# Stick-breaking attention: score banks kept across stages, and the per-head schedule

A Trainium2 kernel in raw Bass, reviewed for correctness before it was run.

## The reference

~~~python
import jax, jax.numpy as jnp
from jax import lax
import numpy as np
import jax
import jax.numpy as jnp
D_MODEL = 2048
BATCH = 1
SEQ = 256
DEPTH = 1
N_META = 16
SB_HEADS = 8
SB_HEAD_DIM = D_MODEL // 16
SB_WIDTH = SB_HEADS * SB_HEAD_DIM
POOL_WINDOWS = (2, 4, 8, 16)
POOL_GROUPS = len(POOL_WINDOWS)
POOL_WIDTH = D_MODEL // 2
POOL_GROUP_DIM = POOL_WIDTH // POOL_GROUPS
Q_BLOCK = 128
RMS_EPS = 1e-6
IN_SIZES = (SB_WIDTH, SB_WIDTH, SB_WIDTH, SB_WIDTH, POOL_WIDTH, POOL_WIDTH, D_MODEL, D_MODEL)
IN_COLS = sum(IN_SIZES)
def rmsnorm(x, gain):
    xf = x.astype(jnp.float32)
    y = xf * lax.rsqrt(jnp.mean(xf * xf, axis=-1, keepdims=True) + RMS_EPS)
    return (y * gain.astype(jnp.float32)).astype(x.dtype)
def stick_breaking_block(q_blk, k_pre, v_pre, q0):
    nq = q_blk.shape[1]
    nk = k_pre.shape[1]
    z = jnp.einsum('bqhd,bkhd->bhqk', q_blk.astype(jnp.float32), k_pre.astype(jnp.float32)) * (SB_HEAD_DIM ** -0.5)
    qpos = q0 + jnp.arange(nq)
    kpos = jnp.arange(nk)
    causal = kpos[None, :] < qpos[:, None]
    log_1m_beta = jnp.where(causal, jax.nn.log_sigmoid(-z), 0.0)
    between = lax.cumsum(log_1m_beta, axis=3, reverse=True) - log_1m_beta
    a = jnp.where(causal, jnp.exp(jax.nn.log_sigmoid(z) + between), 0.0)
    o = jnp.einsum('bhqk,bkhd->bqhd', a, v_pre.astype(jnp.float32))
    return o
def stick_breaking_attention(q, k, v):
    L = q.shape[1]
    bounds = [(0, N_META)] + [(s, min(s + Q_BLOCK, L)) for s in range(N_META, L, Q_BLOCK)]
    outs = [stick_breaking_block(q[:, s:e], k[:, :e], v[:, :e], s) for (s, e) in bounds]
    return jnp.concatenate(outs, axis=1)
def multiscale_pool(u):
    L = u.shape[1]
    wmax = max(POOL_WINDOWS)
    c = jnp.cumsum(jnp.pad(u, ((0, 0), (wmax, 0), (0, 0))), axis=1)
    steps = jnp.arange(1, L + 1, dtype=jnp.float32)[None, :, None]
    outs = []
    for g, w in enumerate(POOL_WINDOWS):
        sl = slice(g * POOL_GROUP_DIM, (g + 1) * POOL_GROUP_DIM)
        win_sum = c[:, wmax:, sl] - c[:, wmax - w:wmax - w + L, sl]
        cnt = jnp.minimum(steps, float(w))
        outs.append(win_sum / cnt - u[:, :, sl])
    return jnp.stack(outs, axis=2)
def hybrid_layer(x, gain, w_in, pool_w, pool_scale, w_attn_up, w_pool_up, w_out):
    B, L, _ = x.shape
    h = rmsnorm(x, gain)
    zin = h @ w_in.astype(h.dtype)
    cuts = np.cumsum(IN_SIZES)[:-1].tolist()
    q, k, v, g_attn, u, g_pool, m_attn, m_pool = jnp.split(zin, cuts, axis=-1)
    q = q.reshape(B, L, SB_HEADS, SB_HEAD_DIM)
    k = k.reshape(B, L, SB_HEADS, SB_HEAD_DIM)
    v = v.reshape(B, L, SB_HEADS, SB_HEAD_DIM)
    o_attn = stick_breaking_attention(q, k, v).reshape(B, L, SB_WIDTH)
    o_attn = (o_attn * jax.nn.silu(g_attn.astype(jnp.float32))).astype(x.dtype)
    y_attn = o_attn @ w_attn_up.astype(x.dtype)
    pooled = multiscale_pool(u.astype(jnp.float32))
    mixed = jnp.einsum('blgc,gcd->blgd', pooled, pool_w.astype(jnp.float32)).reshape(B, L, POOL_WIDTH)
    o_pool = (mixed * pool_scale.astype(jnp.float32) * jax.nn.silu(g_pool.astype(jnp.float32))).astype(x.dtype)
    y_pool = o_pool @ w_pool_up.astype(x.dtype)
    merged = jax.nn.sigmoid(m_attn) * y_attn + jax.nn.sigmoid(m_pool) * y_pool
    return x + merged @ w_out.astype(x.dtype)
def first_inputs(seed: int = 0) -> dict:
    key = jax.random.key(seed)
    ks = jax.random.split(key, 10)
    f32 = jnp.float32
    x = jax.random.normal(ks[0], (BATCH, SEQ, D_MODEL), f32)
    meta_tokens = jax.random.normal(ks[1], (N_META, D_MODEL), f32)
    norm_gain = 1.0 + 0.02 * jax.random.normal(ks[2], (DEPTH, D_MODEL), f32)
    w_in = jax.random.normal(ks[3], (DEPTH, D_MODEL, IN_COLS), f32) * D_MODEL ** -0.5
    pool_w = jax.random.normal(ks[4], (DEPTH, POOL_GROUPS, POOL_GROUP_DIM, POOL_GROUP_DIM), f32) * POOL_GROUP_DIM ** -0.5
    pool_scale = 1.0 + 0.1 * jax.random.normal(ks[5], (DEPTH, POOL_WIDTH), f32)
    w_attn_up = jax.random.normal(ks[6], (DEPTH, SB_WIDTH, D_MODEL), f32) * SB_WIDTH ** -0.5
    w_pool_up = jax.random.normal(ks[7], (DEPTH, POOL_WIDTH, D_MODEL), f32) * POOL_WIDTH ** -0.5
    w_out = jax.random.normal(ks[8], (DEPTH, D_MODEL, D_MODEL), f32) * D_MODEL ** -0.5
    final_gain = 1.0 + 0.02 * jax.random.normal(ks[9], (D_MODEL,), f32)
    return {"x": x, "meta_tokens": meta_tokens, "norm_gain": norm_gain, "w_in": w_in,
            "pool_w": pool_w, "pool_scale": pool_scale, "w_attn_up": w_attn_up,
            "w_pool_up": w_pool_up, "w_out": w_out, "final_gain": final_gain}
def first_block(x, meta_tokens, norm_gain, w_in, pool_w, pool_scale, w_attn_up, w_pool_up, w_out, final_gain):
    B = x.shape[0]
    meta = jnp.broadcast_to(meta_tokens.astype(x.dtype)[None], (B, N_META, x.shape[2]))
    hs = jnp.concatenate([meta, x], axis=1)
    for layer in range(DEPTH):
        hs = hybrid_layer(hs, norm_gain[layer], w_in[layer], pool_w[layer], pool_scale[layer],
                          w_attn_up[layer], w_pool_up[layer], w_out[layer])
    return rmsnorm(hs, final_gain)[:, N_META:]
CHUNK = 64
RET_HEADS = 8
RET_DK = D_MODEL // 16
RET_DV = D_MODEL // RET_HEADS
GDN_HEADS = 16
GDN_DK = D_MODEL // GDN_HEADS
GDN_DV = D_MODEL // GDN_HEADS
CONV_K = 4
XATTN_HEADS = 4
XATTN_DH = D_MODEL // XATTN_HEADS
MEM_TOKENS = 256
D_FF = 4 * D_MODEL
ROPE_THETA = 10000.0
NORM_EPS = 1e-6
GDN_QKV = 2 * GDN_HEADS * GDN_DK + GDN_HEADS * GDN_DV
IN_SPLITS = (RET_HEADS * RET_DK, RET_HEADS * RET_DK, RET_HEADS * RET_DV, RET_HEADS * RET_DV,
             GDN_QKV, GDN_HEADS, GDN_HEADS, GDN_HEADS * GDN_DV, D_MODEL, D_MODEL)
IN_WIDTH = sum(IN_SPLITS)
def rms_norm(x, g):
    xf = x.astype(jnp.float32)
    y = xf * lax.rsqrt(jnp.mean(xf * xf, axis=-1, keepdims=True) + NORM_EPS)
    return (y * g.astype(jnp.float32)).astype(x.dtype)
def l2_normalize(t):
    return t * lax.rsqrt(jnp.sum(t * t, axis=-1, keepdims=True) + 1e-6)
def rope(t, positions):
    d = t.shape[-1]
    inv_freq = 1.0 / (ROPE_THETA ** (jnp.arange(0, d, 2, dtype=jnp.float32) / d))
    ang = positions.astype(jnp.float32)[..., None] * inv_freq
    cos = jnp.cos(ang)[:, :, None, :]
    sin = jnp.sin(ang)[:, :, None, :]
    t1, t2 = t[..., : d // 2], t[..., d // 2:]
    return jnp.concatenate([t1 * cos - t2 * sin, t1 * sin + t2 * cos], axis=-1)
def to_chunks(t):
    b, s, h, d = t.shape
    return t.reshape(b, s // CHUNK, CHUNK, h, d).transpose(1, 0, 3, 2, 4)
def from_chunks(t):
    n, b, h, c, d = t.shape
    return t.transpose(1, 0, 3, 2, 4).reshape(b, n * c, h, d)
def causal_conv(t, w):
    c = t.shape[-1]
    return lax.conv_general_dilated(
        t, w.astype(t.dtype)[:, None, :], window_strides=(1,),
        padding=[(CONV_K - 1, 0)], dimension_numbers=("NWC", "WIO", "NWC"),
        feature_group_count=c)
def retention_chunked(q, k, v):
    b, _, h, dk = q.shape
    dv = v.shape[-1]
    idx = jnp.arange(CHUNK, dtype=jnp.float32)
    log_gamma = jnp.log1p(-jnp.exp2(-5.0 - jnp.arange(RET_HEADS, dtype=jnp.float32)))
    intra_decay = jnp.exp(log_gamma[:, None, None] * jnp.abs(idx[:, None] - idx[None, :]))
    q_decay = jnp.exp(log_gamma[:, None] * (idx + 1.0))[:, :, None]
    k_decay = jnp.exp(log_gamma[:, None] * (CHUNK - 1.0 - idx))[:, :, None]
    chunk_decay = jnp.exp(log_gamma * CHUNK)[:, None, None]
    def step(state, xs):
        q_i, k_i, v_i = xs
        scores = jnp.einsum("bhid,bhjd->bhij", q_i, k_i) * intra_decay
        o = (jnp.einsum("bhij,bhje->bhie", scores, v_i)
             + jnp.einsum("bhid,bhde->bhie", q_i * q_decay, state))
        state = state * chunk_decay + jnp.einsum("bhjd,bhje->bhde", k_i * k_decay, v_i)
        return state, o
    s0 = jnp.zeros((b, h, dk, dv), jnp.float32)
    _, o = lax.scan(step, s0, (to_chunks(q), to_chunks(k), to_chunks(v)))
    return from_chunks(o)
def gated_delta_chunked(q, k, v, g, beta):
    b, _, h, dk = q.shape
    dv = v.shape[-1]
    qc, kc, vc = to_chunks(q), to_chunks(k), to_chunks(v)
    gc = to_chunks(g[..., None])[..., 0]
    bc = to_chunks(beta[..., None])
    cum_g = jnp.cumsum(gc, axis=-1)
    causal = jnp.tril(jnp.ones((CHUNK, CHUNK), dtype=bool))
    strict = jnp.tril(jnp.ones((CHUNK, CHUNK), dtype=bool), -1)
    decay = jnp.exp(jnp.where(causal, cum_g[..., :, None] - cum_g[..., None, :], -jnp.inf))
    kb = kc * bc
    eye = jnp.eye(CHUNK, dtype=jnp.float32)
    m = jnp.where(strict, jnp.einsum("nbhid,nbhjd->nbhij", kb, kc) * decay, 0.0)
    t = lax.linalg.triangular_solve(eye + m, jnp.broadcast_to(eye, m.shape),
                                    left_side=True, lower=True, unit_diagonal=True)
    u = t @ (vc * bc)
    w = t @ (kb * jnp.exp(cum_g)[..., None])
    qk = jnp.einsum("nbhid,nbhjd->nbhij", qc, kc) * decay
    def step(state, xs):
        q_i, k_i, u_i, w_i, g_i, qk_i = xs
        v_new = u_i - w_i @ state
        o = (q_i * jnp.exp(g_i)[..., None]) @ state + qk_i @ v_new
        g_last = g_i[..., -1:]
        state = (state * jnp.exp(g_last)[..., None]
                 + jnp.einsum("bhcd,bhce->bhde", k_i * jnp.exp(g_last - g_i)[..., None], v_new))
        return state, o
    s0 = jnp.zeros((b, h, dk, dv), jnp.float32)
    _, o = lax.scan(step, s0, (qc, kc, u, w, cum_g, qk))
    return from_chunks(o)
def hybrid_mixer(h, positions, w_in, conv_w, a_log, dt_bias, ret_gn_g, gdn_norm_g, w_out):
    f32 = jnp.float32
    b, s, _ = h.shape
    proj = h @ w_in
    (rq, rk, rv, rg, gqkv, ga, gb, gz, gate_a, gate_b) = jnp.split(
        proj, np.cumsum(IN_SPLITS)[:-1].tolist(), axis=-1)
    rq = rope(rq.astype(f32).reshape(b, s, RET_HEADS, RET_DK), positions)
    rk = rope(rk.astype(f32).reshape(b, s, RET_HEADS, RET_DK), positions) * (RET_DK ** -0.5)
    rv = rv.astype(f32).reshape(b, s, RET_HEADS, RET_DV)
    yr = retention_chunked(rq, rk, rv)
    mu = jnp.mean(yr, axis=-1, keepdims=True)
    var = jnp.mean(jnp.square(yr - mu), axis=-1, keepdims=True)
    yr = (yr - mu) * lax.rsqrt(var + 1e-5) * ret_gn_g.astype(f32).reshape(RET_HEADS, RET_DV)
    yr = jax.nn.silu(rg.astype(f32)) * yr.reshape(b, s, RET_HEADS * RET_DV)
    gqkv = jax.nn.silu(causal_conv(gqkv, conv_w)).astype(f32)
    gq, gk, gv = jnp.split(gqkv, [GDN_HEADS * GDN_DK, 2 * GDN_HEADS * GDN_DK], axis=-1)
    gq = l2_normalize(gq.reshape(b, s, GDN_HEADS, GDN_DK)) * (GDN_DK ** -0.5)
    gk = l2_normalize(gk.reshape(b, s, GDN_HEADS, GDN_DK))
    gv = gv.reshape(b, s, GDN_HEADS, GDN_DV)
    beta = jax.nn.sigmoid(gb.astype(f32))
    log_a = -jnp.exp(a_log.astype(f32)) * jax.nn.softplus(ga.astype(f32) + dt_bias.astype(f32))
    yg = gated_delta_chunked(gq, gk, gv, log_a, beta)
    yg = yg * lax.rsqrt(jnp.mean(yg * yg, axis=-1, keepdims=True) + NORM_EPS) * gdn_norm_g.astype(f32)
    yg = jax.nn.silu(gz.astype(f32)) * yg.reshape(b, s, GDN_HEADS * GDN_DV)
    merged = jax.nn.sigmoid(gate_a.astype(f32)) * yr + jax.nn.sigmoid(gate_b.astype(f32)) * yg
    return merged.astype(h.dtype) @ w_out
def cross_attention(h, mem_n, w_q, w_kv, w_o):
    f32 = jnp.float32
    b, s, _ = h.shape
    q = (h @ w_q).reshape(b, s, XATTN_HEADS, XATTN_DH).astype(f32)
    k, v = jnp.split(mem_n @ w_kv, 2, axis=-1)
    k = k.reshape(b, -1, XATTN_HEADS, XATTN_DH).astype(f32)
    v = v.reshape(b, -1, XATTN_HEADS, XATTN_DH).astype(f32)
    scores = jnp.einsum("bshd,bmhd->bhsm", q, k) * (XATTN_DH ** -0.5)
    p = jax.nn.softmax(scores, axis=-1)
    o = jnp.einsum("bhsm,bmhd->bshd", p, v).reshape(b, s, D_MODEL).astype(h.dtype)
    return o @ w_o
def second_inputs(seed: int = 0) -> dict:
    key = jax.random.key(seed)
    ks = jax.random.split(key, 24)
    f32 = jnp.float32
    def dense(k, shape, fan_in):
        return jax.random.normal(k, shape, f32) * (fan_in ** -0.5)
    def gain(k, shape):
        return 1.0 + 0.02 * jax.random.normal(k, shape, f32)
    dt = jnp.exp(jax.random.uniform(ks[5], (DEPTH, GDN_HEADS), f32)
                 * (jnp.log(0.1) - jnp.log(0.001)) + jnp.log(0.001))
    return {
        "x": jax.random.normal(ks[0], (BATCH, SEQ, D_MODEL), f32),
        "mem": jax.random.normal(ks[1], (BATCH, MEM_TOKENS, D_MODEL), f32),
        "positions": jnp.broadcast_to(jnp.arange(SEQ, dtype=jnp.int32), (BATCH, SEQ)),
        "norm_mix_g": gain(ks[2], (DEPTH, D_MODEL)),
        "w_in": dense(ks[3], (DEPTH, D_MODEL, IN_WIDTH), D_MODEL),
        "conv_w": dense(ks[4], (DEPTH, CONV_K, GDN_QKV), CONV_K),
        "gdn_a_log": jnp.log(jax.random.uniform(ks[6], (DEPTH, GDN_HEADS), f32, 1.0, 16.0)),
        "gdn_dt_bias": dt + jnp.log(-jnp.expm1(-dt)),
        "ret_gn_g": gain(ks[7], (DEPTH, RET_HEADS * RET_DV)),
        "gdn_norm_g": gain(ks[8], (DEPTH, GDN_DV)),
        "w_out": dense(ks[9], (DEPTH, D_MODEL, D_MODEL), D_MODEL),
        "norm_x_g": gain(ks[10], (DEPTH, D_MODEL)),
        "norm_mem_g": gain(ks[11], (DEPTH, D_MODEL)),
        "w_xq": dense(ks[12], (DEPTH, D_MODEL, D_MODEL), D_MODEL),
        "w_xkv": dense(ks[13], (DEPTH, D_MODEL, 2 * D_MODEL), D_MODEL),
        "w_xo": dense(ks[14], (DEPTH, D_MODEL, D_MODEL), D_MODEL),
        "norm_ffn_g": gain(ks[15], (DEPTH, D_MODEL)),
        "w_ff1": dense(ks[16], (DEPTH, D_MODEL, D_FF), D_MODEL),
        "w_ff2": dense(ks[17], (DEPTH, D_FF, D_MODEL), D_FF),
        "norm_final_g": gain(ks[18], (D_MODEL,)),
    }
def second_block(x, mem, positions, norm_mix_g, w_in, conv_w, gdn_a_log, gdn_dt_bias,
              ret_gn_g, gdn_norm_g, w_out, norm_x_g, norm_mem_g, w_xq, w_xkv, w_xo,
              norm_ffn_g, w_ff1, w_ff2, norm_final_g):
    for l in range(DEPTH):
        h = rms_norm(x, norm_mix_g[l])
        x = x + hybrid_mixer(h, positions, w_in[l], conv_w[l], gdn_a_log[l], gdn_dt_bias[l],
                             ret_gn_g[l], gdn_norm_g[l], w_out[l])
        h = rms_norm(x, norm_x_g[l])
        mem_n = rms_norm(mem, norm_mem_g[l])
        x = x + cross_attention(h, mem_n, w_xq[l], w_xkv[l], w_xo[l])
        h = rms_norm(x, norm_ffn_g[l])
        x = x + jnp.square(jax.nn.relu(h @ w_ff1[l])) @ w_ff2[l]
    return rms_norm(x, norm_final_g)
def setup_inputs(seed=0):
    out = dict(first_inputs(seed))
    for name, value in second_inputs(seed + 1).items():
        if name != "x":
            out[name + "_2"] = value
    return out
def reference(
    x, meta_tokens, norm_gain, w_in, pool_w, pool_scale, w_attn_up, w_pool_up, w_out,
    final_gain, mem_2, positions_2, norm_mix_g_2, w_in_2, conv_w_2, gdn_a_log_2, gdn_dt_bias_2,
    ret_gn_g_2, gdn_norm_g_2, w_out_2, norm_x_g_2, norm_mem_g_2, w_xq_2, w_xkv_2, w_xo_2,
    norm_ffn_g_2, w_ff1_2, w_ff2_2, norm_final_g_2,
):
    x = first_block(
        x, meta_tokens, norm_gain, w_in, pool_w, pool_scale, w_attn_up, w_pool_up, w_out,
        final_gain,
    )
    return second_block(
        x, mem_2, positions_2, norm_mix_g_2, w_in_2, conv_w_2, gdn_a_log_2, gdn_dt_bias_2,
        ret_gn_g_2, gdn_norm_g_2, w_out_2, norm_x_g_2, norm_mem_g_2, w_xq_2, w_xkv_2, w_xo_2,
        norm_ffn_g_2, w_ff1_2, w_ff2_2, norm_final_g_2,
    )
_drawn_inputs = setup_inputs
def setup_inputs(seed=0):
    import zlib
    import numpy as np
    out = dict(_drawn_inputs(seed))
    spreads = {}
    factors = {'norm_gain': 4.155,
     'norm_mix_g_2': 3.348,
     'ret_gn_g_2': 8.0,
     'gdn_norm_g_2': 8.0,
     'norm_x_g_2': 8.0,
     'norm_mem_g_2': 8.0,
     'norm_ffn_g_2': 13.912,
     'norm_final_g_2': 7.729}
    for name, (base, spread) in spreads.items():
        noise = np.random.default_rng([zlib.crc32(name.encode()), seed]).standard_normal(out[name].shape)
        drawn = base * np.exp(spread * noise) if base else spread * noise
        out[name] = jnp.asarray(drawn.astype(out[name].dtype))
    for name, factor in factors.items():
        out[name] = (out[name] * factor).astype(out[name].dtype)
    return out
~~~

## The kernel before

This version passed the check below.

Parts that the change does not touch are left out, as marked.

~~~python
import numpy as np
import concourse.bass as bass
from concourse import mybir
ALU = mybir.AluOpType
ACT = mybir.ActivationFunctionType
F32 = mybir.dt.float32
F32R = mybir.dt.float32r
I32 = mybir.dt.int32
P = P_ = 128
D = 2048
NT = 16
T = 256
META = 16
L = T + META
UNIT = 2048
PI = float(np.pi)
def pairs():
    out = []
    def add(tag, i, src, c0, nu=2, r0=0, kt=8, nc=256):
        out.append((tag, i, src, r0, c0, nu, kt, nc))
    for j in range(4):
        add("u", j, "w_in", 4096 + 256 * j)
# ... lines 23 to 68 left out
VEC = {}
# ... lines 70 to 73 left out
NVEC = sum(n for _, n in VEC.values())
CON = {}
# ... lines 76 to 79 left out
NCON = sum(n for _, n in CON.values())
# ... lines 81 to 111 left out
class Ring:
    def __init__(self, places):
        self.places, self.turn, self.freed, self.held = list(places), 0, {}, set()
    def take(self):
        while True:
            self.turn += 1
            p = self.places[self.turn % len(self.places)]
            if p not in self.held:
                return p, self.freed.get(p)
    def free(self, p, name, value):
        self.held.discard(p)
        self.freed[p] = (name, value)
class Plan:
# ... lines 125 to 133 left out
RAW, SPL = 3, 3
COLS = [(0, 256, 0), (256, 400, 112), (400, 416, 240)]
def make_plan():
    P = Plan()
# ... lines 138 to 174 left out
    waiting = []
    def pair(kind, tag, ready, evac, half=False, lazy=False, hooks={}, defer=False):
        t, idx, src, r0, c0, nu, kt, nc = order[done["pair"]]
        assert t == tag, (t, tag)
# ... lines 179 to 182 left out
        for k in range(nu):
            j = done["unit"]
            done["unit"] += 1
            lo_to(2 * (j + SPL - 1))
            hi_to(j + SPL)
            if (j, 0) in hooks:
                hooks[j, 0]()
            add("mm", (j, 0))
            if (j, 1) in hooks:
                hooks[j, 1]()
            if half:
                slot()
            lo_to(2 * (j + SPL) - 1)
            add("mm", (j, 1))
            if k == 0:
                while waiting:
                    waiting.pop()()
            if k == nu - 1:
                def read():
                    name, value = evac(tag, idx, bank, last)
                    main.free(bank, name, value)
                if defer:
                    waiting.append(read)
                else:
                    read()
            slot()
            if not (lazy and k == nu - 1):
                lo_to(2 * (j + SPL))
    def evac(stage, idx, b, full, by="ev", **more):
        s = 0 if stage in ("u", "k", "v", "gab", "res", "rv", "mk", "mv") else up("sum")
        return add(stage, idx, b=b, full=full, sum=s, ev=up(by), **more)
    def emptied(r):
        return ("sum", r["sum"]) if r["sum"] else ("ev", r["ev"])
    load = lambda n: add("load_hs", n)
    load(0)
    load_to(1)
    load(1)
    load(2)
    load_to(2)
    load(3)
    add("load_con", 0)
    load_to(3)
    for k in range(NT):
        add("a1", k, hi=up("a_hi"), lo=up("a_lo"))
        if k == 1:
            lo_to(2)
    lo_to(4)
    for j in range(8):
        add("sq0", j, sq=up("nrm_act"), s=up("nrm_vec") if j else 0)
    P.sum0 = up("nrm_vec")
    add("fold0", 0)
    phase1 = ("a_lo", [at["a1", k]["lo"] for k in range(NT)])
    def first_factor():
        b, f = side.take()
        r = add("r0", 0, b=b, bf=f, full=up("nrm_pe"), a=up("nrm_act", 2), r=up("nrm_vec", 4))
        side.free(b, "nrm_vec", r["r"] - 3)
    def load_rest():
        add("load_rest", 0)
    hooks = {(1, 1): first_factor, (6, 0): load_rest}
    def ev_u(tag, j, bs, full):
        r = evac("u", j, bs, full, pool=up("pooled"))
        return emptied(r)
    for j in range(4):
        pair("W", "u", phase1, ev_u, hooks=hooks)
    def ev_gp(tag, j, bs, full):
        t, f = tmp.take()
        r = evac("gp", j, bs, full, t=t, tf=f, sig=up("sig"), g=up("gated"))
        tmp.free(t, "gated", r["g"])
        return emptied(r)
    for j in range(4):
        pair("T", "gp", phase1, ev_gp)
    def g_mix():
        for g in range(4):
            b, bf = side.take()
            t, tf = tmp.take()
            r = add("mix", g, b=b, bf=bf, t=t, tf=tf, full=up("mix_pe"), x=up("mix_x"), hi=up("b_hi"), lo=up("b_lo"))
            side.free(b, "mix_x", r["x"])
            tmp.free(t, "b_lo", r["lo"])
            yield
    tasks.append(g_mix())
    def ev_plain(stage):
        def f(tag, j, bs, full):
            return emptied(evac(stage, j, bs, full))
        return f
    def ev_v(tag, j, bs, full):
        r = evac("v", j, bs, full)
        tasks.append(g_v(j))
        return emptied(r)
    def g_v(j):
        yield
        for m in range(2):
            b, bf = side.take()
            r = add("vtr", 2 * j + m, b=b, bf=bf, full=up("vtr_pe"), v=up("vtr_vec"))
            side.free(b, "vtr_vec", r["v"])
        yield
    add("pad_k", 0)
    for j in range(4):
        pair("T", "q", phase1, ev_plain("q"))
    for j in range(4):
        pair("W", "k", phase1, ev_plain("k"))
    drain()
    add("pad_v", 0)
    for j in range(4):
        pair("W", "v", phase1, ev_v)
    def g_att(h):
        b, bf = side.take()
        r = add("att_z", h, b=b, bf=bf, full=up("att_pe"), s=up("att_act", 3), sp=up("att_sp"), spc=up("att_pool", 3))
        side.free(b, "att_sp", r["sp"])
        yield
        yield
        b, bf = side.take()
        r = add("att_e", h, b=b, bf=bf, full=up("att_pe"), a=up("att_act"), ac=up("att_pool", 3))
        side.free(b, "att_act", r["a"])
        yield
        b, bf = side.take()
        r = add("att_o", h, b=b, bf=bf, full=up("att_pe"), o=up("att_out"))
        side.free(b, "att_out", r["o"])
        yield
    def g_heads():
        live, h = [], 0
        while h < 8 or live:
            if h < 8:
                live.append(g_att(h))
                h += 1
            for x in list(live):
                if next(x, "end") == "end":
                    live.remove(x)
            yield
    drain()
    tasks.append(g_heads())
    gate = {}
    def ev_gate(stage):
        def f(tag, j, bs, full):
            t, tf = tmp.take()
            gate[0] = t
            return emptied(evac(stage, j, bs, full, t=t, tf=tf, sig=up("sig")))
        return f
    def ev_pu(tag, j, bs, full):
        r = evac("pu", j, bs, full, t=gate[0])
        tmp.free(gate[0], "ev", r["ev"])
        return emptied(r)
    phase_b1 = ("b_lo", [at["mix", k // 2]["lo"] for k in range(8)])
    for j in range(8):
        pair("T", "mp", phase1, ev_gate("mp"))
        pair("T", "pu", phase_b1, ev_pu)
    drain()
    P.pu_end = done["unit"]
    def ev_ga(tag, j, bs, full):
        t, tf = tmp.take()
        t2, tf2 = tmp.take()
        r = evac("ga", j, bs, full, t=t, tf=tf, t2=t2, tf2=tf2, sig=up("sig"), x=up("ga_x", 2), hi=up("b_hi"), lo=up("b_lo"))
        tmp.free(t2, "ga_x", r["x"] - 1)
        tmp.free(t, "b_lo", r["lo"])
        return emptied(r)
    for j in range(4):
        pair("T", "ga", phase1, ev_ga)
    def ev_au(tag, j, bs, full):
        t2, tf2 = tmp.take()
        r = evac("au", j, bs, full, t=gate[0], t2=t2, tf2=tf2, m=up("merged"))
        tmp.free(gate[0], "ev", r["ev"])
        tmp.free(t2, "merged", r["m"])
        return emptied(r)
    phase_b2 = ("b_lo", [at["ga", k // 2]["lo"] for k in range(8)])
    for j in range(8):
        pair("T", "ma", phase1, ev_gate("ma"))
        if j == 7:
            P.h_end = done["unit"]
            for k in range(7):
                add("a2", k, hi=up("a_hi"), lo=up("a_lo"))
        pair("T", "au", phase_b2, ev_au)
    add("a2", 7, hi=up("a_hi"), lo=up("a_lo"))
    P.layer1 = P.n["a_lo"]
    phase2 = ("a_lo", [at["a2", k // 2]["lo"] for k in range(NT)])
    late = []
    def nrm(name, k, first, twice=False):
        t, tf = tmp.take() if not first else (None, None)
        r = add("nrm", (name, k), t=t, tf=tf, x=P.xlast.get(k), sq=up("nrm_act", 2 if twice else 1), s=0 if first else up("nrm_vec"))
        if not first:
            tmp.free(t, "nrm_vec", r["s"])
    begun = set()
    def nrm_add(names, k):
        for name in names:
            nrm(name, k, name not in begun, name == "n2")
            begun.add(name)
    def flush(names):
        while late:
            nrm_add(names, late.pop(0))
    P.xlast = {}
    def ev_res(stage, names):
        def f(tag, idx, bs, full):
            j = idx[1] if isinstance(idx, tuple) else idx
            r = evac("res", (stage, idx), bs, full, j=j, before=P.xlast.get(j))
            P.xlast[j] = r["ev"]
            if names:
                late.append(j)
                if 1 < len(late) and j < 7:
                    nrm_add(names, late.pop(0))
            return emptied(r)
        return f
    def fold(name):
        add("fold", name, s=up("nrm_vec"))
    def finish(name, by="row"):
        b, bf = side.take()
        r = add("fin", name, by=by, b=b, bf=bf, full=up("nrm_pe"), a=up("nrm_act", 2), r=up("nrm_vec", 4))
        side.free(b, "nrm_vec", r["r"] - 3)
    add("begin2", 0, g12=up("nrm_vec"))
    def g_trig():
        add("trig", 0, v=up("trig_vec", 5))
        yield
        add("trig", 1, v=up("trig_vec", 4), a=up("trig_act"))
        yield
        add("trig", 2, v=up("trig_vec", 4), a=up("trig_act"))
        yield
    def early(stage, res, last, keys):
        def f():
            for k in keys:
                add(stage, k, used=last, res=res, hi=up("a_hi"), lo=up("a_lo"))
        return {(last, 0): f}
    def hooks_for(j, stage, res, keys, nu=2):
        return early(stage, res, done["unit"] + nu - 1, keys) if j else {}
    for j in range(8):
        if j == 2:
            tasks.append(g_trig())
        pair("T", "wo", phase2, ev_res("wo", ("n1", "n2")), lazy=j == 7, hooks=hooks_for(j == 7, "a3", "wo", range(8)))
        if 3 <= j < 7:
            for m in range(2):
                k = 2 * (j - 3) + m
                nrm("nm", k, k == 0)
    drain()
    fold("nm")
# ... lines 413 to 468 left out
    def g_ret(h):
# ... lines 470 to 485 left out
        r = add("rav", h, b=(b0, b1), bf=(f0, f1), full=up("ret_pe"), v=up("ret_vec", 8), a=up("ret_act", 2))
        side.held.update((b0, b1))
        yield
        r = add("rn", h, b=(b0, b1), v=up("ret_vec", 4))
# ... lines 490 to 505 left out
    def ev_gab(tag, j, bs, full):
        t, tf = tmp.take()
        r = evac("gab", j, bs, full, t=t, tf=tf)
        tmp.held.add(t)
        tasks.append(g_gab(t))
        return emptied(r)
    pair("G", "gab", phase3, ev_gab, half=True)
    P.cacc, P.used = None, {}
    def ev_conv(n):
        def f(tag, h, bs, full):
            if h == 0 and n == 0:
                add("begin_gdn", 0)
            r = evac("conv", (h, n), bs, full)
# ... lines 519 to 521 left out
    def g_conv(n, h):
# ... lines 523 to 525 left out
        t, tf = tmp.take()
        tmp.held.add(t)
        r = add("cvs", (h, n), t=t, tf=tf, a=up("cnv_act"))
        yield
# ... lines 530 to 548 left out
    def ev_gz(tag, h, bs, full):
        t, tf = tmp.take()
        tmp.held.add(t)
        tasks.append(g_gate("gz", h, t))
        return emptied(evac("gz", h, bs, full, t=t, tf=tf, sig=up("sig")))
# ... lines 554 to 558 left out
    def ev_gtb(tag, h, bs, full):
        t, tf = tmp.take()
        tmp.held.add(t)
        tasks.append(g_gate("gtb", h, t))
        return emptied(evac("gtb", h, bs, full, t=t, tf=tf, sig=up("sig")))
    def g_gdn(h):
# ... lines 565 to 568 left out
        side.free(b1, "gdn_vec", r["a1"])
        side.held.add(b2)
        yield
        b3, f3 = side.take()
# ... lines 573 to 609 left out
        for ch in range(4):
            if ch % 2 == 0:
                bv, fv = side.take()
                side.held.add(bv)
            r = add("g_v", (h, ch), b=bv, bf=fv if ch % 2 == 0 else None, p=up("gdn_pe"), v=up("gdn_vec"))
            if ch % 2 == 1:
# ... lines 616 to 626 left out
        t, tf = tmp.take()
        tmp.held.add(t)
        add("g_sq", h, t=t, tf=tf, a=up("gdn_act"))
        yield
# ... lines 631 to 645 left out
    for h in range(8):
# ... lines 647 to 649 left out
        if h == 7:
            td, f = tmp.take()
            tmp.held.add(td)
            add("diag", 0, t=td, tf=f, v=up("nrm_vec", 2))
        pair("T", "gz", phase3, ev_gz, half=True)
        if h == 7:
            for n in range(2):
                add("load_mb", n)
            b, f = side.take()
            side.held.add(b)
            r = add("rmem", 0, t=td, b=b, bf=f, full=up("nrm_pe"))
            tmp.free(td, "nrm_pe", r["full"])
# ... lines 662 to 751 left out
    for b in range(8):
        for j in range(4):
            pair("T", "f1", phase8, ev_f1, half=b == 0 and j == 0, defer=b == 0 and j == 0)
        phase_b = ("b_lo", [at["f1", (b, k // 2)]["lo"] for k in range(8)])
        for j in range(8):
# ... lines 757 to 761 left out
    for j in range(8):
        add("out", j, v=up("out_vec", 2))
    assert done["unit"] == len(units) and done["pair"] == len(order) and not tasks
    return P
def program(nc, A):
    P = make_plan()
    at, units = P.at, P.units
    sems = {}
    def S(name):
        if name not in sems:
            sems[name] = nc.alloc_semaphore("s_" + name)
# ... lines 773 to 795 left out
    AA = ar.get([P_, 2, NT * L], F32R, "AA")
    Ahi, Alo = AA[:, 0, :], AA[:, 1, :]
    X = ar.get([P_, NT, T], F32, "X")
# ... lines 799 to 807 left out
    BB = ar.get([P_, 2, 8 * T], F32R, "BB")
    Bhi = BB[:, 0, :].rearrange("p (a b) -> p a b", a=8)
    Blo = BB[:, 1, :].rearrange("p (a b) -> p a b", a=8)
    q0 = ar.off
    qT = ar.get([P_, 8, T], name="qT")
    kT = ar.get([P_, 8 * L + 112], name="kT")
    v = ar.get([P_, 3, 1024], name="v")
    Macc_end = ar.off + 4 * NT * T
    Macc = ar.get([P_, NT, T], name="Macc")
    spb = [ar.get([P_, 416], name=f"sp{i}") for i in range(3)]
    ab = [ar.get([P_, 416], name=f"att{i}") for i in range(2)]
    r0 = ar.get([P_, L], name="r0")
# ... lines 820 to 852 left out
    ST = ar.get([P_, 2, 384], name="ST")
# ... lines 854 to 891 left out
    HALF = [slice(0, 64), slice(64, 128)]
# ... lines 893 to 896 left out
    S_ = place(A_off + 4 * NT * L + 4 * NT * T, [P_, 2, 128], name="state")
# ... lines 898 to 916 left out
    double = [nc.alloc_psum_tensor(f"double{i}", [P_, 1024], F32) for i in range(2)]
    bank = {i: nc.alloc_psum_tensor(f"bank{i}", [P_, 512], F32) for i in range(2, 6)}
# ... lines 919 to 943 left out
        w = units[j][2] * units[j][3] // 2
        return slice(k * w, (k + 1) * w)
    def A2(t, j):
        return t[:, 2 * j * T:2 * (j + 1) * T]
    def G2(h, s):
        return flat(Gt[h % 2][:, 2 * s:2 * s + 2, :])
    rx = r0[:, META:L].unsqueeze(1).broadcast_to([P_, 2, T])
    c2 = cosb[:, :].unsqueeze(1).broadcast_to([P_, 2, T])
    s2 = sinb[:, :].unsqueeze(1).broadcast_to([P_, 2, T])
    SC = float(512 ** -0.5)
    HS = [0] * 2 + [1] * 4 + [2] * 4 + [3] * 6
    HS_AT = [(0, 2), (2, 6), (6, 10), (10, 16)]
    TOKEN = {"mem": (fmem, "nm"), "tok": (ftok, "n2")}
    ROW = {"n1": rs1, "n3": rs, "n4": rs, "n5": rs}
    RET_END = P.n["ret_m"]
    gdn_end = at["g_end", 7]["m"]
    def tensor_program(q):
        asked = {}
        def free(f):
            if f:
                q.wait_ge(S(f[0]), f[1])
        def ones_sum(r, src, n):
            q.matmul(bank[r["b"]][:, 0:n], C("ones"), src, start=True, stop=True, skip_group_check=True).then_inc(S("nrm_pe"), 1)
        def mm_group(out, lhsT, rhs, start=True, stop=True):
            return q.matmul(out, lhsT, rhs, start=start, stop=stop, skip_group_check=True)
        def transpose(out, in_, ident=None):
            return q.transpose(out, in_, C("ident") if ident is None else ident)
        def operand(pr, a):
            if pr["ready"][0] == "b_lo":
                return BB[:, :, a * T:(a + 1) * T]
            if pr["kind"] == "W":
                o, n = a * L, L
            elif pr["tag"] in ("gp", "q", "mp", "ga", "ma"):
                o, n = a * L + META, T
            else:
                o, n = a * T, T
            return AA[:, :, o:o + n]
        def mm(key):
            j, half = key
            pi, k, kt, nc_ = units[j]
            pr = P.pairs[pi]
            kind, out = pr["kind"], double[pr["bank"]]
            if k == 0 and half == 0:
                free(pr["freed"])
            q.wait_ge(S("w_lo"), 2 * j + half + 1)
            s = j % SPL
            wh = whi[s][:, 0:kt * nc_].rearrange("p (t c) -> p t c", t=kt)
            wl = wlo[s][:, 0:kt * nc_].rearrange("p (t c) -> p t c", t=kt)
            for i in range(half * kt // 2, (half + 1) * kt // 2):
                a = k * kt + i
                name, ready = pr["ready"]
                if asked.get(name, 0) < ready[a]:
                    asked[name] = ready[a]
                    q.wait_ge(S(name), ready[a])
                both = operand(pr, a)
                hh, hl = both[:, 0, :], both[:, 1, :]
                first, last = k == 0 and i == 0, k == pr["nu"] - 1 and i == kt - 1
                for m in range(1 if kind == "G" else 2):
                    cs = slice(m * 128, (m + 1) * 128)
                    if kind == "W":
                        o = out[:, m * 512:m * 512 + L]
                        mm_group(o, wh[:, i, cs], hh, start=first, stop=False)
                        mm_group(o, wh[:, i, cs], hl, start=False, stop=False)
                        ins = mm_group(o, wl[:, i, cs], hh, start=False, stop=last)
                    elif kind == "N":
                        o = out[:, m * 512:(m + 1) * 512]
                        mm_group(o, hh[:, cs], wh[:, i, :], start=first, stop=False)
                        mm_group(o, hh[:, cs], wl[:, i, :], start=False, stop=False)
                        ins = mm_group(o, hl[:, cs], wh[:, i, :], start=False, stop=last)
                    else:
                        n, c = (nc_, slice(0, nc_)) if kind == "G" else (128, cs)
                        mm_group(out[0:n, m * 512:m * 512 + 2 * T], wh[:, i, c], both, start=first, stop=False)
                        ins = mm_group(out[0:n, m * 512:m * 512 + T], wl[:, i, c], hh, start=False, stop=last)
            if half == 1:
                ins.then_inc(S("w_used"), 1)
        def s_r0(_, r):
            free(r["bf"])
            q.wait_ge(S("ld_con"), 16)
            q.wait_ge(S("nrm_vec"), P.sum0)
            ones_sum(r, acc0[:, 0:L], L)
        def s_mix(g, r):
            free(r["bf"])
            q.wait_ge(S("ld_pw"), 16)
            q.wait_ge(S("pooled"), at["u", g]["pool"])
            for m in range(2):
                for k in range(2):
                    ins = mm_group(bank[r["b"]][:, m * T:(m + 1) * T], poolw[:, 2 * g + k, m * 128:(m + 1) * 128],
                                   pooled[:, 2 * g + k, :], start=m == 0 and k == 0, stop=k == 1)
            ins.then_inc(S("mix_pe"), 1)
        def s_vtr(h, r):
            free(r["bf"])
            q.wait_ge(S("pad"), 2)
            q.wait_ge(S("ev"), at["v", h // 2]["ev"])
            for k in range(3):
                o = h % 2 * L + k * 128
                ins = transpose(bank[r["b"]][:, k * 128:(k + 1) * 128], vst[:, o:o + 128])
            ins.then_inc(S("vtr_pe"), 1)
        def s_att_z(h, r):
            free(r["bf"])
            q.wait_ge(S("pad"), 1)
            q.wait_ge(S("ev"), at["k", min(h + 1, 7) // 2]["ev"])
            for k, (lo, hi, c) in enumerate(COLS):
                ins = mm_group(bank[r["b"]][:, lo:hi], kT[:, h * L + k * 128:h * L + (k + 1) * 128], qT[:, h, c:T])
            ins.then_inc(S("att_pe"), 1)
        def s_att_e(h, r):
            free(r["bf"])
            q.wait_ge(S("att_pool"), at["att_z", h]["spc"])
            sp = spb[h % 3]
            for k, (lo, hi, c) in enumerate(COLS):
                mm_group(bank[r["b"]][:, lo:hi], kT[:, h * L + k * 128:h * L + (k + 1) * 128], qT[:, h, c:T], stop=False)
                for k2 in range(k, 3):
                    lo2, hi2, c2_ = COLS[k2]
                    ins = mm_group(bank[r["b"]][:, lo + c2_ - c:hi], C("ntri") if k2 == k else C("nones"), sp[:, lo2:hi2],
                                   start=False, stop=k2 == 2)
            ins.then_inc(S("att_pe"), 1)
        def s_att_o(h, r):
            free(r["bf"])
            q.wait_ge(S("vtr_vec"), at["vtr", min(h + 1, 7)]["v"])
            q.wait_ge(S("att_pool"), at["att_e", h]["ac"])
            for k, (lo, hi, c) in enumerate(COLS):
                ins = mm_group(bank[r["b"]][:, c:T], v[:, k, h * 128:(h + 1) * 128], ab[h % 2][:, lo:hi], start=k == 0, stop=k == 2)
            ins.then_inc(S("att_pe"), 1)
        def s_fin(name, r):
            free(r["bf"])
            if r["by"] == "row":
                q.wait_ge(S("nrm_vec"), at["fold", name]["s"])
                ones_sum(r, acc[name][:, 0:T], T)
            else:
                src = TOKEN[name][1]
                q.wait_ge(S("nrm_vec"), P.mixed if name == "tok" else at["fold", src]["s"])
                for k in range(2):
                    ins = mm_group(bank[r["b"]][:, k:k + 1], acc[src][:, k * 128:(k + 1) * 128], C("ones")[:, 0:1])
                ins.then_inc(S("nrm_pe"), 1)
        def s_mixf(_, r):
            free(r["bf"])
            q.wait_ge(S("nrm_vec"), P.mixed)
            ones_sum(r, acc["n2"][:, 0:T], T)
        def s_gab1(_, r):
            free(r["bf"])
            q.wait_ge(S("ev"), at["gab", 0]["ev"])
            for k in range(2):
                ins = transpose(bank[r["b"]][:, 32 * k:32 * (k + 1)], tmps[r["t"]][0:32, k * 128:(k + 1) * 128], C("ident")[0:32, 0:32])
            ins.then_inc(S("gab_pe"), 1)
        def s_gab2(_, r):
            free(r["bf"])
            q.wait_ge(S("gab_vec"), at["gab1", 0]["v"])
            for k in range(2):
                mm_group(bank[r["b"]][:, k * 16:(k + 1) * 16], C("ltc"), la[:, k, :])
                ins = mm_group(bank[r["b"]][:, 32 + k * 16:32 + (k + 1) * 16], C("su"), la[:, k, :])
            ins.then_inc(S("gab_pe"), 1)
        def s_rope(key, r):
            h, n = key
            free(r["bf"])
            q.wait_ge(S("ev"), at[("rq", "rk")[n], h]["ev"])
            mm_group(bank[r["b"]][:, :], C("rot"), f2(rqk[h % 2][n])).then_inc(S("ret_pe"), 1)
        def s_rsc(key, r):
            h, e = key
            free(r["bf"])
            q.wait_ge(S("ret_vec"), at["rope", (h, 1)]["v"])
            mm_group(bank[r["b"]][:, 0:256], rr[1][:, e, 0:128], rr[0][:, e, :])
            mm_group(bank[r["b"]][:, 256:384], rr[1][:, e, 128:256], rr[0][:, e, 128:256]).then_inc(S("ret_pe"), 1)
        def s_rav(h, r):
            free(r["bf"][0])
            free(r["bf"][1])
            q.wait_ge(S("ev"), at["rv", h]["ev"])
            q.wait_ge(S("ret_vec"), at["rsc", (h, 1)]["v"])
            V_ = rv[h % 2]
            for e in range(2):
                b, cs = bank[r["b"][e]], slice(e * 256, (e + 1) * 256)
                mm_group(b[:, 0:256], ST[:, e, 0:128], V_[:, 0, cs])
                mm_group(b[:, 256:512], ST[:, e, 128:256], V_[:, 0, cs], start=True, stop=False)
                ins = mm_group(b[:, 256:512], ST[:, e, 256:384], V_[:, 1, cs], start=False, stop=True)
            ins.then_inc(S("ret_pe"), 1)
        def s_rtr(key, r):
            h, e = key
            free(r["bf"])
            q.wait_ge(S("ret_vec"), at["rn", h]["v"])
            for d in range(2):
                for n in range(2):
                    ins = transpose(bank[r["b"]][:, d * T + n * 128:d * T + (n + 1) * 128], yn[:, 2 * e + n, d * 128:(d + 1) * 128])
            ins.then_inc(S("ret_pe"), 1)
        def s_cvn(key, r):
            free(r["bf"])
            q.wait_ge(S("ones_r"), 1)
            q.wait_ge(S("cnv_act"), at["cvq", key]["a"])
            mm_group(bank[r["b"]][:, :], ones_r[:, :], cacc_r[:, :], start=True, stop=False)
            q.wait_ge(S("cnv_vec"), at["cvl", key]["lo"])
            mm_group(bank[r["b"]][:, :], ones_r[:, :], tmps_r[r["t"]][:, :], start=False, stop=True).then_inc(S("cnv_pe"), 1)
        def got(what, h):
            name, value = at["got", (what, h)]
            q.wait_ge(S(name), value)
        def s_g_dec(h, r):
            hd = [2 * h, 2 * h, 2 * h + 1, 2 * h + 1]
            k_ = qkv[1]
            free(r["f1"])
            q.wait_ge(S("gab_vec"), at["gab1", 0]["v"])
            for k in range(4):
                ins = mm_group(bank[r["b1"]][:, k * 128:(k + 1) * 128], la[:, k % 2, hd[k]:hd[k] + 1].broadcast_to([P_, 128]), C("ltc"))
            ins.then_inc(S("gdn_pe"), 1)
            free(r["f2"])
            got("k", h)
            for k in range(4):
                ins = mm_group(bank[r["b2"]][:, k * 128:(k + 1) * 128], k_[:, k, :], k_[:, k, :])
            ins.then_inc(S("gdn_pe"), 1)
        def s_g_mat(h, r):
            free(r["f3"])
            got("q", h)
            for k in range(4):
                ins = mm_group(bank[r["b3"]][:, k * 128:(k + 1) * 128], qkv[1][:, k, :], qkv[0][:, k, :])
            ins.then_inc(S("gdn_pe"), 1)
        def s_g_inv0(h, r):
            free(r["f1"])
            q.wait_ge(S("gdn_vec"), at["g_mat", h]["m"])
            for k in range(4):
                ins = transpose(bank[r["b1"]][:, k * 128:(k + 1) * 128], Mn[h % 2][:, k, :])
# ... lines 1159 to 1195 left out
        def s_g_v(key, r):
# ... lines 1197 to 1204 left out
            if ch:
                q.wait_ge(S("gdn_act"), at["g_w", h]["w"])
                q.wait_ge(S("gdn_vec"), at["g_o", (h, ch - 1)]["s"])
                for g in range(2):
                    ins = mm_group(b[rows, g * 128:(g + 1) * 128], Mn[s][:, 2 * g + t_, rows], S_[:, g, :], start=False, stop=True)
            ins.then_inc(S("gdn_pe"), 1)
        def s_g_o(key, r):
# ... lines 1212 to 1216 left out
            for g in range(2):
                o = bank[r["b1"]][:, g * 64:(g + 1) * 64]
                if ch:
                    mm_group(o, S_[:, g, :], qg[s][:, 2 * g + t_, rows], start=True, stop=False)
                ins = mm_group(o, vn[rows, g, :], qkt[s][rows, 2 * g + t_, rows], start=not ch, stop=True)
            ins.then_inc(S("gdn_pe"), 1)
# ... lines 1223 to 1251 left out
        def s_x_o(key, r):
# ... lines 1253 to 1261 left out
            ins.then_inc(S("xat_pe"), 1)
        own = {"r0": s_r0, "mix": s_mix, "vtr": s_vtr, "att_z": s_att_z, "att_e": s_att_e, "att_o": s_att_o, "fin": s_fin,
               "mixf": s_mixf, "gab1": s_gab1, "gab2": s_gab2, "rope": s_rope, "rsc": s_rsc, "rav": s_rav, "rtr": s_rtr,
               "cvn": s_cvn, "g_dec": s_g_dec, "g_mat": s_g_mat, "g_inv0": s_g_inv0, "g_up": s_g_up, "g_down": s_g_down,
# ... lines 1266 to 1272 left out
    def scalar_program(q):
# ... lines 1274 to 1315 left out
        def s_att_z(h, r):
            q.wait_ge(S("vtr_pe"), 8)
            if h >= 3:
                q.wait_ge(S("att_pe"), at["att_e", h - 3]["full"])
            q.wait_ge(S("att_pe"), r["full"])
            sp = spb[h % 3]
            q.activation(sp[:, :], bank[r["b"]][:, 0:416], ACT.Abs).then_inc(S("att_act"), 1)
            q.wait_ge(S("att_act"), r["s"] - 2)
            q.activation(sp[:, :], sp[:, :], ACT.Exp, scale=-1.0).then_inc(S("att_act"), 1)
            q.wait_ge(S("att_act"), r["s"] - 1)
            q.activation(sp[:, :], sp[:, :], ACT.Ln, bias=1.0).then_inc(S("att_act"), 1)
        def s_att_e(h, r):
            if h >= 2:
                q.wait_ge(S("att_pe"), at["att_o", h - 2]["full"])
            q.wait_ge(S("att_pe"), r["full"])
            q.activation(ab[h % 2][:, :], bank[r["b"]][:, 0:416], ACT.Exp).then_inc(S("att_act"), 1)
        def sigmoid_in_place(_, r):
            q.wait_ge(S("ev"), r["ev"])
# ... lines 1334 to 1511 left out
        def s_f1(i, r):
# ... lines 1513 to 1520 left out
            b_hi(i[1], r)
        own = {"hi": s_hi, "a1": s_a1, "sq0": s_sq0, "r0": s_r0, "gp": s_gp, "mix": s_mix, "att_z": s_att_z, "att_e": s_att_e,
               "mp": sigmoid_in_place, "ma": sigmoid_in_place, "ga": s_ga, "a2": s_a2, "nrm": s_nrm, "fin": s_fin, "mixf": s_mixf,
               "a3": gained("a3", lambda k: g12[:, k:k + 1]), "a5": gained("a5", lambda k: V("norm_x_g_2", k)),
# ... lines 1525 to 1533 left out
    def vector_program(q):
# ... lines 1535 to 1628 left out
        def s_q(j, r):
            if j == 0:
                q.wait_ge(S("a_lo"), NT)
            full(r)
            x = qT[:, 2 * j:2 * j + 2, :]
            summed(x, r)
            stt(x, x, float(128 ** -0.5), rx, ALU.mult, ALU.mult).then_inc(S("ev"), 1)
        def s_k(j, r):
            full(r)
            for m in range(2):
                h = 2 * j + m
                ins = tt(kT[:, h * L:(h + 1) * L], double[r["b"]][:, m * 512:m * 512 + L], r0[:, :], ALU.mult)
            ins.then_inc(S("ev"), 1)
        def s_v(j, r):
# ... lines 1643 to 1653 left out
        def s_att_z(h, r):
            q.wait_ge(S("att_act"), r["s"])
            sp = spb[h % 3][:, :]
            stt(sp, bank[r["b"]][:, 0:416], 0.0, sp, ALU.max, ALU.add).then_inc(S("att_sp"), 1)
        def s_att_o(h, r):
            q.wait_ge(S("att_pe"), r["full"])
            q.tensor_copy(qT[:, h, :], bank[r["b"]][:, 0:T]).then_inc(S("att_out"), 1)
        def gate_in(scale):
            def f(_, r):
# ... lines 1663 to 1674 left out
        def s_ga(j, r):
# ... lines 1676 to 1683 left out
            q.wait_ge(S("ga_x"), r["x"] - 1)
            tt(x, x, flat(qT[:, 2 * j:2 * j + 2, :]), ALU.mult).then_inc(S("ga_x"), 1)
            b_lo(j, r)
        def s_au(j, r):
# ... lines 1688 to 1757 left out
        def s_trig(n, r):
# ... lines 1759 to 1761 left out
            MAGIC = 12582912.0
            PI_IN = 3.1415925
# ... lines 1764 to 1920 left out
        def s_cvq(key, r):
            h, n = key
            if h and n:
                q.wait_ge(S("gdn_pe"), at["g_inv0", h - 1]["p2"])
            elif h:
# ... lines 1926 to 2005 left out
        def s_g_o(key, r):
            h, ch = key
            s, t_ = h % 2, ch // 2
            if ch < 3:
# ... lines 2010 to 2013 left out
                for g in range(2):
# ... lines 2015 to 2017 left out
                    else:
                        stt(S_[:, g, :], S_[:, g, :], elast[s][:, 2 * g + t_, ch % 2:ch % 2 + 1], src, ALU.mult, ALU.add).then_inc(S("gdn_vec"), 1)
            if h and ch == 0:
                q.wait_ge(S("gdn_m"), at["g_end", h - 1]["m"])
            q.wait_ge(S("gdn_pe"), r["p"])
# ... lines 2023 to 2114 left out
    def gpsimd_program(q):
        def causal(buf):
            for lo, n, b0 in ((0, 128, META), (256, 128, 0), (400, 16, 0)):
                q.affine_select(out=buf[:, lo:lo + n], in_=buf[:, lo:lo + n], compare_op=ALU.is_gt, fill=0.0, base=b0,
                                pattern=[[1, n]], channel_multiplier=-1).then_inc(S("att_pool"), 1)
        for stage, key in P.steps:
            r = at.get((stage, key))
            if stage == "pad_k":
                q.wait_ge(S("a_lo"), NT)
                q.wait_ge(S("nrm_vec"), at["r0", 0]["r"])
                q.memset(kT[:, 8 * L:8 * L + 112], 0.0).then_inc(S("pad"), 1)
            elif stage == "pad_v":
                q.wait_ge(S("b_lo"), at["mix", 3]["lo"])
                q.memset(vst[:, 2 * L:2 * L + 112], 0.0).then_inc(S("pad"), 1)
            elif stage == "att_z":
                q.wait_ge(S("att_sp"), r["sp"])
                causal(spb[key % 3])
            elif stage == "att_e":
                q.wait_ge(S("att_act"), r["a"])
                causal(ab[key % 2])
            elif stage == "begin2":
# ... lines 2136 to 2226 left out
def kernel(**inputs):
    import concourse.bacc as bacc
    from concourse.bass_utils import run_bass_kernel_spmd as run
    nc = bacc.Bacc("TRN2", target_bir_lowering=False, num_devices=1)
    arrays = layout(inputs)
    A = {k: nc.dram_tensor(f"in_{k}", a.shape, mybir.dt.from_np(a.dtype), kind="ExternalInput").ap() for k, a in arrays.items()}
    A["out"] = nc.dram_tensor("out_0", (P, NT, T), F32, kind="ExternalOutput").ap()
# ... lines 2234 to 2238 left out
~~~

## The change

The attention stage computed the scores z = kᵀq twice per head, once for the softplus and again as the base of the exponent. The new version keeps the PSUM bank of the first computation reserved until the exponent stage. It then adds the triangular and all-ones products of the softplus directly onto the scores held there. This saves three matmuls and one bank take per head. Heads now start every second slot, so that only one score bank is held at a time.

~~~diff
--- before.py
+++ after.py
@@ -286,25 +286,25 @@
         pair("W", "v", phase1, ev_v)
     def g_att(h):
         b, bf = side.take()
         r = add("att_z", h, b=b, bf=bf, full=up("att_pe"), s=up("att_act", 3), sp=up("att_sp"), spc=up("att_pool", 3))
-        side.free(b, "att_sp", r["sp"])
-        yield
-        yield
-        b, bf = side.take()
-        r = add("att_e", h, b=b, bf=bf, full=up("att_pe"), a=up("att_act"), ac=up("att_pool", 3))
+        side.held.add(b)
+        yield
+        yield
+        r = add("att_e", h, b=b, full=up("att_pe"), a=up("att_act"), ac=up("att_pool", 3))
         side.free(b, "att_act", r["a"])
         yield
         b, bf = side.take()
         r = add("att_o", h, b=b, bf=bf, full=up("att_pe"), o=up("att_out"))
         side.free(b, "att_out", r["o"])
         yield
     def g_heads():
-        live, h = [], 0
+        live, h, slots = [], 0, 0
         while h < 8 or live:
-            if h < 8:
+            if h < 8 and slots % 2 == 0:
                 live.append(g_att(h))
                 h += 1
+            slots += 1
             for x in list(live):
                 if next(x, "end") == "end":
                     live.remove(x)
             yield
@@ -1045,13 +1045,11 @@
             for k, (lo, hi, c) in enumerate(COLS):
                 ins = mm_group(bank[r["b"]][:, lo:hi], kT[:, h * L + k * 128:h * L + (k + 1) * 128], qT[:, h, c:T])
             ins.then_inc(S("att_pe"), 1)
         def s_att_e(h, r):
-            free(r["bf"])
             q.wait_ge(S("att_pool"), at["att_z", h]["spc"])
             sp = spb[h % 3]
             for k, (lo, hi, c) in enumerate(COLS):
-                mm_group(bank[r["b"]][:, lo:hi], kT[:, h * L + k * 128:h * L + (k + 1) * 128], qT[:, h, c:T], stop=False)
                 for k2 in range(k, 3):
                     lo2, hi2, c2_ = COLS[k2]
                     ins = mm_group(bank[r["b"]][:, lo + c2_ - c:hi], C("ntri") if k2 == k else C("nones"), sp[:, lo2:hi2],
                                    start=False, stop=k2 == 2)
~~~

## The check

The check is the build for the chip, then a run in the instruction-level simulator with its race detector on. The run must end, and the outputs must be finite and agree with the reference within bounds. The ways it can end:

A. it passes
B. a data race: two accesses to the same memory (SBUF, PSUM or DRAM) that nothing orders, a PSUM bank conflict among them
C. a semaphore race: a wait that different increments can meet, or an increment or clear that is not ordered with a wait and can change what the wait sees
D. deadlock or hang: instructions wait on each other for ever, whether the build finds the cycle, the simulator stops, or the run times out
E. NaN or inf turns up in an output or on the way
F. wrong values: finite, but they differ from the reference by more than the check allows
G. a read of memory that was never written or still holds another tile's data, or an access out of bounds
H. the build refuses the kernel: no space, an operand or instruction that the hardware rules do not allow, or a check of the builder such as low-precision accumulation
I. the chip stops the program with an error

## The review, before the run

**PSUM contents between att_z and att_e (least trusted).** The change depends on z still being an accumulation base when `s_att_e` runs.

`s_att_z` is unchanged. It issues three matmuls into one bank over `COLS` = (0,256), (256,400), (400,416), and each uses `mm_group`'s default `start=True`. The Trainium skill's page "PSUM — Partial Sum Buffer" says such a matmul clears the written-bits of the whole 2 KiB bank in the quadrants it writes, and leaves the data alone.

All three outputs cover 128 partitions and lie in one bank (416 fp32 of 512). The bits evolve as follows:
- After k=0, bits are set on 0:256.
- After k=1, the bank is cleared and bits are set on 256:400.
- After k=2, the bank is cleared and bits are set on 400:416 only.

z is still readable, so the softplus path is right. `s_att_e` now issues only `start=False` matmuls:
- k=0, k2=0 writes 0:256 where the bits are clear, so it overwrites z with ntri·sp. Then k2=1 adds on 112:256 and k2=2 adds on 240:256.
- k=1, k2=1 overwrites 256:400, and k2=2 then adds on 384:400.
- k=2 adds onto z at 400:416, the only columns that come out right.

The old code tolerated the three starts. Each column group's z matmul was followed at once by all its additions, so a later clear only hit finished columns.

**Does the simulator clear bank-wide?** `s_mix` needs it to. Its start is `m == 0 and k == 0`, so columns 256:512 must be found clear. The side ring has at most the four banks 2..5. `r0` writes 272 columns of one of them before any mix. The four mix takes go round the ring, so one lands in that bank, whose columns 256:272 still hold r0's sums. With a clear limited to the written columns, that mix would have added onto stale sums, yet the earlier version passed.

**Size of the error.** For 400 of 416 columns the exponent loses z. The weight becomes exp(−softplus(z)+between) in place of exp(z−softplus(z)+between), which is 1−beta where beta belongs. With `norm_gain` scaled by 4.155, z has a spread of about 17, so the weights are unrelated to the right ones. All 8 heads feed o_attn and the residual, so the output moves far beyond rounding. The damaged exponents are sums of non-positive terms, so exp stays at or below 1 and no inf arises there.

**Checked and found safe.**
- Bank write-after-read: ACT's Abs reads z. DVE's `stt` reads it after `att_act` ≥ s, then raises `att_sp`. Pool waits on that and gives three `att_pool` increments. PE waits for `spc` before writing, so the chain is complete without `bf`.
- Ring: `side.held.add(b)` keeps the bank, and `side.free(b, "att_act", r["a"])` discards it from `held` after the Exp. In slot 2h+2 the older head runs first, so att_e(h) frees before att_z(h+1) takes. One held bank of four cannot exhaust the ring.
- Schedule: att_z(h) is at slot 2h, att_e at 2h+2, att_o at 2h+3. Any leftover work is finished by `drain()`.
- `spb[h % 3]`: att_e(h-3) is at slot 2h−4, before att_z(h). `ab[h % 2]`: att_o(h-2) is at slot 2h−1, before att_e(h). Every attention wait points to an earlier step, so there is no cycle.
- Counts: `up` gives values in plan order. `att_act` still gets 3+1 per head, `att_pool` 3+3 and `att_pe` 3.
- `qT[:, h, :]` is overwritten by att_o's copy after `att_pe`, and att_e no longer reads it.
- Build: the removed `bf` field is no longer read by att_e. Shapes are unchanged, and `skip_group_check=True` covers adding after a stop.

A 0.03, B 0.01, C 0.005, D 0.01, E 0.01, F 0.92, G 0.005, H 0.01, I 0.00

Forecast: F.

## The result

The version gave wrong values.

~~~text
output 0 (1, 256, 2048): relative error 1.217e+00 (under 2e-2 is asked for); farthest at (0, 120, 265): -22.167335510253906 for 23.599584579467773
~~~

## The repair

A later version passed the same check. Against the failing version:

~~~diff
--- before.py
+++ after.py
@@ -1037,19 +1037,19 @@
             for k in range(3):
                 o = h % 2 * L + k * 128
                 ins = transpose(bank[r["b"]][:, k * 128:(k + 1) * 128], vst[:, o:o + 128])
             ins.then_inc(S("vtr_pe"), 1)
         def s_att_z(h, r):
             free(r["bf"])
             q.wait_ge(S("pad"), 1)
             q.wait_ge(S("ev"), at["k", min(h + 1, 7) // 2]["ev"])
             for k, (lo, hi, c) in enumerate(COLS):
-                ins = mm_group(bank[r["b"]][:, lo:hi], kT[:, h * L + k * 128:h * L + (k + 1) * 128], qT[:, h, c:T])
+                ins = mm_group(bank[r["b"]][:, lo:hi], kT[:, h * L + k * 128:h * L + (k + 1) * 128], qT[:, h, c:T], start=k == 0, stop=k == 2)
             ins.then_inc(S("att_pe"), 1)
         def s_att_e(h, r):
             q.wait_ge(S("att_pool"), at["att_z", h]["spc"])
             sp = spb[h % 3]
             for k, (lo, hi, c) in enumerate(COLS):
                 for k2 in range(k, 3):
                     lo2, hi2, c2_ = COLS[k2]
                     ins = mm_group(bank[r["b"]][:, lo + c2_ - c:hi], C("ntri") if k2 == k else C("nones"), sp[:, lo2:hi2],
                                    start=False, stop=k2 == 2)
~~~

## Why

The fault lies between an unchanged line and a deleted one. `s_att_z` issues three matmuls into one PSUM bank, over `COLS = [(0, 256, 0), (256, 400, 112), (400, 416, 240)]`, and passes no flags. The helper `def mm_group(out, lhsT, rhs, start=True, stop=True)` therefore makes each one a starting matmul.

A starting matmul clears the written-bits of the whole 2 KiB bank in the quadrants it writes, leaves the data alone, and sets the bits of its own columns. The Trainium skill's page "PSUM — Partial Sum Buffer" states this. The bits of the bank then go as follows:

- After k=0, columns 0:256 are set.
- After k=1, the bank is cleared and only 256:400 are set.
- After k=2, the bank is cleared and only 400:416 are set.

The data of all 416 columns is still there, so the softplus path on the scalar and vector engines reads the right z.

The change deleted the line in `s_att_e` that recomputed z with `stop=False`. What remains there passes `start=False` throughout. A matmul without start overwrites where the bit is clear and adds where it is set:

- k=0, k2=0 writes 0:256 with clear bits, so it replaces z. k2=1 then adds on 112:256 and k2=2 on 240:256.
- k=1, k2=1 replaces z on 256:400, and k2=2 adds on 384:400.
- k=2 finds 400:416 set and adds onto z, as meant.

So 400 of 416 columns lose z from the exponent. If `ntri` holds the negative triangle with its diagonal, as its use suggests, the weight carries exp(−softplus(z)), which is 1−beta, in place of beta. `norm_gain` is scaled by 4.155, so z has a spread near 4.155² ≈ 17, and the weights bear no likeness to the right ones. All eight heads are hit. With those signs the damaged exponents are sums of non-positive terms, so losing z brings no new overflow, which fits a finite output with relative error 1.217e+00.

The earlier version had the same three starts in `s_att_z` and was right, because nothing was added onto those scores. Its `s_att_e` recomputed z in a bank it took afresh, also with three starts, and there each column group's starting z matmul was followed at once by all its additions, so a later clear met only finished columns.

The repair changes one line, to `start=k == 0, stop=k == 2`. The k=0 matmul clears the bank once. The k=1 and k=2 matmuls find their bits clear, overwrite stale data and set the bits. All 416 columns then stay marked until `s_att_e`, whose products add onto z. The columns of the three groups are disjoint and each output covers all 128 partitions, so this is the skill page's idiom of a start only on the first matmul in the bank. It is a cure: the values change, and no check was loosened.

By the same page the stop flag does not affect the bits, so `stop=k == 2` should not be needed. No run separates it from the start flag.

The held bank, the two-slot spacing of heads and the dropped `free(r["bf"])` stand unchanged in the passing version, so none of them had to be mended. The error's exact size, and the sign at (0, 120, 265), are not derived here.

## On a chip

Yes: a trn2 chip would give wrong values too, with no error raised. The skill's PSUM page reports the bank-wide clearing of the written-bits as measured on silicon, and says that when one group's start clears another's bits only a comparison against a reference catches it. This version was not run on a chip in anything shown.

## The review in hindsight

The review named the cause and the right letter. The deciding step was to follow the written-bits, and not the data, through `s_att_z`: "After k=2, the bank is cleared and bits are set on 400:416 only", and then to take the `start=False` products of `s_att_e` group by group against those bits.

It also asked whether the simulator clears the whole bank, and answered from `s_mix`, whose `start=m == 0 and k == 0` needs columns 256:512 to be found clear in a bank where `r0` had written 272 columns. That used the passing version as evidence. It also explained why the old `s_att_e` worked with three starts of its own, which is what makes the untouched starts of `s_att_z` the place to look.

One step leaned on something not visible: the statement that the weight becomes 1−beta depends on the contents of `ntri`, whose definition is left out. The forecast did not hang on it, since losing z from 400 of 416 columns is enough.

## What to carry to other kernels

When a change makes a PSUM bank outlive its first use and adds to it later, recheck the start flags of the matmuls that filled it, even if those lines are untouched. Several starting matmuls into disjoint columns of one bank, on the same quadrants, leave all their data readable, but of their columns only the last one's still accumulate. Write down the set of marked columns after each matmul, for each bank and 32-partition quadrant, and compare it with the columns that the next `start=False` matmul means to add to. For disjoint column groups in one bank that are to be added to later, check that no start falls on their bank and quadrants between a group's first matmul and its last addition; a start on the first matmul issued there and on none of the later ones, as in the repair, is sound if this first matmul writes every quadrant that the later ones write.
